# A change to a kernel

A Trainium2 kernel in raw Bass. Each change is traced through the code before it is run; then its result is given, and at the end why.

## The inputs

From the reference program:

~~~python
D_MODEL = 1024
BATCH = 1
SEQ = 1024
DEPTH = 2
N_A_LAYERS = DEPTH // 2
N_B_LAYERS = DEPTH - N_A_LAYERS
M_HEADS = 4
M_V_DIM = D_MODEL // M_HEADS
M_QK_DIM = M_V_DIM // 2
M_CHUNK = 128
GATE_CAP = 15.0
M_IN_DIM = 2 * M_HEADS * M_QK_DIM + 2 * D_MODEL + 2 * M_HEADS
A_HEADS = 16
A_KV_HEADS = 4
A_GROUP = A_HEADS // A_KV_HEADS
A_HEAD_DIM = 64
WINDOW = 128
ROPE_DIM = A_HEAD_DIM // 4
ROPE_THETA = 500000.0
D_FF = 4 * D_MODEL
DEEPNORM_ALPHA = (2 * DEPTH) ** 0.25
DEEPNORM_BETA = (8 * DEPTH) ** -0.25
LN_EPS = 1e-5
RMS_EPS = 1e-6
N_MOD = 6
kernel_name = "yoco_mlstm_swa_sink_hybrid"
F32 = jnp.float32
_drawn_inputs = setup_inputs
def setup_inputs(seed: int = 0) -> dict:
    key = jax.random.key(seed)
    ks = jax.random.split(key, 24)
    nrm = jax.random.normal
    D = D_MODEL
    kv_dim = A_KV_HEADS * A_HEAD_DIM
    x = nrm(ks[0], (BATCH, SEQ, D), F32)
    c = nrm(ks[1], (BATCH, D), F32)
    offsets = jax.random.randint(ks[2], (BATCH, 1), 0, 1024, dtype=jnp.int32)
    positions = offsets + jnp.arange(SEQ, dtype=jnp.int32)[None, :]
    ada_w = nrm(ks[3], (DEPTH, D, N_MOD * D), F32) * (0.1 * D ** -0.5)
    ada_b = nrm(ks[4], (DEPTH, N_MOD * D), F32) * 0.01
    kv_ada_w = nrm(ks[5], (D, 2 * D), F32) * (0.1 * D ** -0.5)
    kv_ada_b = nrm(ks[6], (2 * D,), F32) * 0.01
    a_w_in = nrm(ks[7], (N_A_LAYERS, D, M_IN_DIM), F32) * D ** -0.5
    b_i = nrm(ks[8], (N_A_LAYERS, M_HEADS), F32) * 0.01
    b_f = jnp.linspace(3.0, 6.0, M_HEADS, dtype=F32)[None, :] + nrm(ks[9], (N_A_LAYERS, M_HEADS), F32) * 0.01
    a_b_gates = jnp.concatenate([b_i, b_f], axis=-1)
    a_norm_w = 1.0 + 0.02 * nrm(ks[10], (N_A_LAYERS, D), F32)
    a_w_out = nrm(ks[11], (N_A_LAYERS, D, D), F32) * (D ** -0.5 * DEEPNORM_BETA)
    w_k = nrm(ks[12], (D, kv_dim), F32) * D ** -0.5
    w_v = nrm(ks[13], (D, kv_dim), F32) * (D ** -0.5 * DEEPNORM_BETA)
    w_kv = jnp.concatenate([w_k, w_v], axis=-1)
    b_w_q = nrm(ks[14], (N_B_LAYERS, D, A_HEADS * A_HEAD_DIM), F32) * D ** -0.5
    b_sinks = nrm(ks[15], (N_B_LAYERS, A_HEADS), F32) * 0.5
    b_w_o = nrm(ks[16], (N_B_LAYERS, A_HEADS * A_HEAD_DIM, D), F32) * ((A_HEADS * A_HEAD_DIM) ** -0.5 * DEEPNORM_BETA)
    mlp_w_up = nrm(ks[17], (DEPTH, D, D_FF), F32) * D ** -0.5
    mlp_w_down = nrm(ks[18], (DEPTH, D_FF, D), F32) * (D_FF ** -0.5 * DEEPNORM_BETA)
    ln_g = 1.0 + 0.02 * nrm(ks[19], (2 * DEPTH, D), F32)
    ln_b = 0.02 * nrm(ks[20], (2 * DEPTH, D), F32)
    return {"x": x, "c": c, "positions": positions, "ada_w": ada_w, "ada_b": ada_b,
            "kv_ada_w": kv_ada_w, "kv_ada_b": kv_ada_b, "a_w_in": a_w_in, "a_b_gates": a_b_gates,
            "a_norm_w": a_norm_w, "a_w_out": a_w_out, "w_kv": w_kv, "b_w_q": b_w_q,
            "b_sinks": b_sinks, "b_w_o": b_w_o, "mlp_w_up": mlp_w_up, "mlp_w_down": mlp_w_down,
            "ln_g": ln_g, "ln_b": ln_b}
def setup_inputs(seed=0):
    import zlib
    import numpy as np
    out = dict(_drawn_inputs(seed))
    spreads = {}
    factors = {'ada_b': 4.497,
     'kv_ada_w': 4.989,
     'kv_ada_b': 30.505,
     'a_norm_w': 26.567,
     'b_sinks': 38.656}
    for name, (base, spread) in spreads.items():
        noise = np.random.default_rng([zlib.crc32(name.encode()), seed]).standard_normal(out[name].shape)
        drawn = base * np.exp(spread * noise) if base else spread * noise
        out[name] = __import__('jax').numpy.asarray(drawn.astype(out[name].dtype))
    for name, factor in factors.items():
        out[name] = (out[name] * factor).astype(out[name].dtype)
    return out
~~~

## The kernel

This version passes the check below. Parts that the changes do not touch are left out, as marked.

~~~python
import math
from contextlib import ExitStack
import numpy as np
import concourse.bass as bass
from concourse import mybir
F32 = mybir.dt.float32
F32R = mybir.dt.float32r
I32 = mybir.dt.int32
ALU = mybir.AluOpType
ACT = mybir.ActivationFunctionType
P = 128
S = 1024
D = 1024
DFF = 4 * D
T = S // P
K = D // P
HALF = 512
H = 4
DV = D // H
# ... lines 20 to 23 left out
HD = 64
# ... lines 25 to 28 left out
CAP = 15.0
# ... lines 30 to 39 left out
CHUNKS = DFF // HALF
# ... lines 41 to 46 left out
RING = 3
# ... lines 48 to 65 left out
    before = [x for x in range(w) if slot_of(x) == slot_of(w)]
# ... lines 67 to 178 left out
LATE = {1: (108,), 2: (109,), 7: (110, 111), 9: (112,), 10: (113,)}
def build(nc, stream, early, xt, x, consts, out):
    ctx = ExitStack()
    def sb(name, shape, dt=F32, where=ctx):
        return where.enter_context(nc.sbuf_tensor(name, shape, dt))
    def sem(name):
        return ctx.enter_context(nc.semaphore(name))
    with ctx:
        resid = sb("resid", [P, T, H * (DV + 1)])
        with ExitStack() as a:
            early_place = sb("early_place", [P, 8 * D], where=a)
            u_whole = sb("u_whole", [P, K, S], where=a)
        uhi = sb("uhi", [P, K, S], F32R)
        ulo = sb("ulo", [P, K, S], F32R)
        whi = sb("whi", [P, SLOTS, D], F32R)
        wlo = sb("wlo", [P, SLOTS, D], F32R)
        stage = sb("stage", [P, 2, D])
        scratch = sb("scratch", [P, 2, HALF])
        acc = sb("acc", [P, D])
        mods = sb("mods", [P, NVEC, K])
        mulv = sb("mulv", [P, 5, K])
        addv = sb("addv", [P, 5, K])
        fcols = sb("fcols", [P, 7, K])
# ... lines 202 to 208 stand in the diff
        rstd = sb("rstd", [P, 2, 1])
        nmr = sb("nmr", [P, 2, 1])
        sumsq, factor, mean = stats[:, 1, 4:4 + H], stats[:, 1, 0:H], stats[:, 0, H:2 * H]
        with ExitStack() as a:
            cstate = sb("cstate", [P, H, DV + 1], where=a)
        gate_row = sb("gate_row", [P, H * (DV + 1)])
        with ExitStack() as a:
            negm = sb("negm", [HC, P], where=a)
            winter = sb("winter", [HC, P], where=a)
            cols = sb("cols", [P, 5, HC], where=a)
        with ExitStack() as a:
            squares = sb("squares", [P, DV], where=a)
        with ExitStack() as a:
            rope = sb("rope", [P, T, 2 * ROT], where=a)
            angle = sb("angle", [P, T, RH], where=a)
            turns = sb("turns", [P, T, RH], where=a)
            sinks = sb("sinks", [P, AH], where=a)
            posi = sb("posi", [P, T], I32, where=a)
        small = sb("small", [P, 416])
        with ExitStack() as a:
# ... lines 229 to 243 stand in the diff
            hhi = sb("hhi", [P, 4, S], F32R, where=a)
            with ExitStack() as b:
                h_whole = sb("h_whole", [P, 4, S], where=b)
            hlo = sb("hlo", [P, 4, S], F32R, where=a)
        with ExitStack() as a:
            kt = sb("kt", [P, 2, S], where=a)
            vv = sb("vv", [P, T, 4 * HD], where=a)
            probs = sb("probs", [P, 3, GROUP, 2 * P], where=a)
            mask = sb("mask", [P, 2 * P], where=a)
            rtmp = sb("rtmp", [P, 2, 8, ROT], where=a)
            att = sb("att", [P, 2, 6, 2 * GROUP], where=a)
        aux = sb("aux", [P, 8 * D])
        ps = ctx.enter_context(nc.psum_tensor("ps", [P, 8, HALF], F32))
        M = RING
        X = RING + 1
        rows_dram = nc.dram_tensor("rows_dram", (2, HC, P), F32, kind="Internal").ap()
        resid_dram = nc.dram_tensor("resid_dram", (T, P, D), F32, kind="Internal").ap()
        stage_loaded = [sem("stage_loaded0"), sem("stage_loaded1")]
        early_in = [[sem(f"early_in{vec}_{k}") for k in range(K)] for vec in range(2)]
        mod_bias_in = sem("mod_bias_in")
        shift_sums = sem("shift_sums")
        first_mod = sem("first_mod")
        u_made_by_act = sem("u_made_by_act")
# ... lines 267 to 274 left out
        consts_in = sem("consts_in")
# ... lines 276 to 285 left out
        gate_e = sem("gate_e")
        gate_v = sem("gate_v")
# ... lines 288 to 344 left out
        def fr(ap):
            return ap.bitcast(F32)
# ... lines 347 to 351 left out
            def mark(self, ins):
                ins.then_inc(self.sem, 1)
                self.n += 1
                self.eng.wait_ge(self.sem, self.n)
# ... lines 356 to 367 left out
        def gate_tanh(nh, t):
            if nh == 0:
                return scratch[:, t % 2, :]
            return (dmat[:] if t % 2 == 0 else ktok[:, 1]).rearrange("p h n -> p (h n)")
        def probs_of(n):
            if n % 4 < 3:
                return probs[:, n % 4]
            return scratch[:].rearrange("p a (g k) -> p (a g) k", k=2 * P)
        def loaded(eng, n, i=0, per=0):
            eng.wait_ge(stage_loaded[n % 2], 16 * (n // 2 + 1) + 8 * per * i)
        block = ctx.enter_context(nc.Block())
        @block.sync
        def _(sp):
            sp.dma_start(cs[:, 0, :], consts["c"]).then_inc(c_in, 16)
            for vec in range(2):
                for k in range(K):
                    sp.dma_start(early_chunk(vec, k),
                                 early[2 * vec + k // 4][:, k % 4 * D:(k % 4 + 1) * D]).then_inc(early_in[vec][k], 16)
            for k in range(K):
                if k < 2:
                    sp.dma_start(stage[:, k, :], stream[k]).then_inc(stage_loaded[k], 16)
                sp.dma_start(resid[:, k, 0:S], xt[k]).then_inc(xt_in[k], 16)
            with sp.Fori(1, N_LOADS // 2) as i:
                for b in range(2):
                    sp.wait_ge(loads_used, 2 * i + (b - 1))
                    sp.dma_start(stage[:, b, :], stream[2 * i + b]).then_inc(stage_loaded[b], 16)
            for t in range(T):
                sp.wait_ge(final_ready, t + 1)
                sp.dma_start(out[t * P:(t + 1) * P, :], resid[:, t, 0:D]).then_inc(stored, 16)
            sp.wait_ge(stored, 16 * T)
        @block.gpsimd
        def _(pool):
# ... lines 400 to 406 stand in the diff
            def chunk_rows(w, c, dst, landed):
                src = rows_dram[w].rearrange("(h t) n -> t h n", t=T)[c]
                pool.dma_start(dst, src.partition_broadcast(P)).then_inc(landed, 16)
            def fetch_rows(c):
                if c:
                    pool.wait_ge(s_ready, c)
                chunk_rows(1, c, decay_rows[:].rearrange("p (h n) -> p h n", h=H), winter_in)
                chunk_rows(0, c, dmat[:], negm_in)
            def mask_decay(c):
                pool.wait_ge(d_ready, c + 1)
                pool.affine_select(out=dmat[:], in_=dmat[:], compare_op=ALU.is_ge, fill=0.0, base=0,
                                   pattern=[[0, H], [1, P]], channel_multiplier=-1).then_inc(d_masked, 1)
            for c in range(2):
                fetch_rows(c)
                mask_decay(c)
            for c in range(T):
                if c + 2 < T:
                    fetch_rows(c + 2)
                pool.wait_ge(ms_ready, c + 1)
                pool.tensor_tensor(mean, mean, neghalf[:], ALU.pow).then_inc(rms_ready, 1)
                if c + 2 < T:
                    mask_decay(c + 2)
            pool.wait_ge(num_done, H * T)
            pool.wait_ge(state_done, H * (T - 1))
            for t in range(T):
                pool.dma_start(resid[:, t, 0:D], x[t * P:(t + 1) * P, :]).then_inc(x_in, 16)
# ... lines 433 to 442 left out
            def spill(t):
                pool.wait_ge(xhat_ready, T + t + 1)
                pool.dma_start(resid_dram[t], resid[:, t, 0:D]).then_inc(spilled, 16)
# ... lines 446 to 467 left out
                pool.wait_ge(den_ready, n + 1)
                pool.tensor_tensor(probs_of(n)[:, :, lo:], probs_of(n)[:, :, lo:],
                                   att[:, p % 2, 5, 4 * r:4 * r + 4].unsqueeze(2).to_broadcast([P, GROUP, 2 * P - lo]),
                                   ALU.mult).then_inc(p_scaled, 1)
            for p in range(PAIRS):
                for r in range(2):
                    scale_probs(2 * p + r)
                t = p + 1 - T
                if 0 <= t < T:
                    pool.wait_ge(scores, 2 * (T + t) + 2)
                    if t:
                        pool.wait_ge(resid_in, 16 * t)
                    pool.dma_start(resid[:, t, 0:D], resid_dram[t]).then_inc(resid_in, 16)
            pool.wait_ge(pv_done, UNITS)
            pool.wait_ge(h_written, 2 * T)
            load_rows(2)
            for t in range(T):
                norm_scale(2, t)
            pool.wait_ge(h_written, 3 * T)
            load_rows(3)
            for t in range(T):
                norm_scale(3, t)
        @block.scalar
# ... lines 491 to 497 stand in the diff
            act.activation(cs[:, 1, :], cs[:, 0, :], ACT.Exp, scale=-1.0).then_inc(gate_e, 1)
            def split(n, w, i=0, per=0):
                if is_scaled(w):
                    act.wait_ge(scaled, SCALED_BEFORE[n] + 1 + 4 * i)
                else:
                    loaded(act, n, i, per)
                former = former_in_slot(w)
                if former is not None:
                    if early_release(former):
                        act.wait_ge(released, early_release(former))
                    else:
                        act.wait_ge(group_done, groups_through(former) + 24 * i)
                act.activation(whi[:, slot_of(w), :], stage[:, n % 2, :], ACT.Copy).then_inc(hi_ready, 1)
            def splits(*blocks):
                for w in blocks:
                    split(NUMBER["w", w], w)
            splits(0)
            for k in range(K):
                if k == 1:
                    splits(1)
                act.wait_ge(first_mod, 1 if k < 2 else 2)
                act.wait_ge(xt_in[k], 16)
                act.activation(resid[:, k, HALF:S], resid[:, k, HALF:S], ACT.Identity, scale=mulv[:, 0, k:k + 1],
                               bias=addv[:, 0, k:k + 1]).then_inc(u_made_by_act, 1)
# ... lines 522 to 529 stand in the diff
                    g = FIRST["qk"] + 2 * n + half
                    act.wait_ge(group_done, g + 1)
                    act.activation(qk[:, 4 * half:4 * half + 4, n * P:(n + 1) * P],
                                   ps[:, g % RING, :].rearrange("p (c t) -> p c t", c=4), ACT.Copy,
                                   scale=1.0 if n < H else 1.0 / math.sqrt(P)).then_inc(act_evac, 1)
            evac_qk(0)
# ... lines 536 to 542 stand in the diff
            act.wait_ge(gate_v, 4)
            act.activation(gt[:, 2, 0:HC], gt[:, 1, HC:2 * HC], ACT.Exp, scale=-1.0).then_inc(gate_e, 1)
            act.wait_ge(gate_v, 5)
            act.activation(gt[:, 3, 0:HC], gt[:, 2, HC:2 * HC], ACT.Ln).then_inc(gate_e, 1)
            splits(7)
            evac_qk(2)
            splits(8)
            evac_qk(3)
            splits(9)
            evac_qk(4)
            splits(10)
            row = scratch[0:HC].rearrange("p a (b n) -> p (a b) n", n=P)
            act.wait_ge(gate_v, 10)
            act.activation(winter[:], row[:, 4, :], ACT.Exp, scale=-1.0, bias=m_prev_col)
            act.activation(row[:, 5, :], row[:, 3, :], ACT.Exp, bias=negm[:, P - 1:P])
            act.activation(row[:, 6, :], row[:, 7, :], ACT.Exp, scale=-1.0).then_inc(gate_e, 1)
            for n, w in ((5, 11), (6, 12), (7, 13)):
                evac_qk(n)
                splits(w)
            splits(14, 15, 16, 17)
            def decays(c):
                act.wait_ge(negm_in, 16 * (c + 1))
                for h in range(H):
                    last = act.activation(dmat[:, h, :], dmat[:, h, :], ACT.Exp,
                                          bias=cols[:, 0, h * T + c:h * T + c + 1])
                last.then_inc(d_ready, 1)
            def keys_by_token(c):
# ... lines 570 to 572 left out
                for h in range(H):
                    last = act.activation(ktok[:, c % 2, h, :], ps[:, X + 1, h * P:(h + 1) * P], ACT.Copy,
# ... lines 575 to 581 left out
            def head_out(c, h):
                at = h % 2 * HALF + h // 2 * DV
                return qk[:, c, at:at + DV]
# ... lines 585 to 590 left out
            for c in range(T):
# ... lines 592 to 608 left out
                for h in range(H):
                    act.activation(head_out(c, h), head_out(c, h), ACT.Copy,
                                   scale=factor[:, h:h + 1]).then_inc(hs_ready, 1)
                evac_o(0, c)
            def make_u(event, t, mul, add):
                cut = slice(t * P, (t + 1) * P)
                act.wait_ge(tr_done, 2 * (event + t) + 1)
                for k in range(4):
                    last = act.activation(u_whole[:, k, cut], ps[:, X + 2 * (t % 2), k * P:(k + 1) * P],
# ... lines 618 to 620 left out
                for j in range(2):
                    act.wait_ge(tr_taken[j], event + t + 1)
                    act.activation(uhi[:, 4 * j:4 * j + 4, cut], u_whole[:, 4 * j:4 * j + 4, cut],
                                   ACT.Copy).then_inc(ut_hi, 1)
            def make_gate_row(g):
                for half in range(2):
                    act.wait_ge(group_done, g + half + 1)
                    act.activation(gate_row[:, half * HALF:(half + 1) * HALF], ps[:, (g + half) % RING, :],
                                   ACT.Identity, bias=ones[:, 0:1]).then_inc(act_evac, 1)
            def scale_rows(j, *rows):
                act.wait_ge(rows_in, 32 * (j + 1))
                for row in rows:
                    last = act.activation(row, row, ACT.Copy, scale=ALPHA)
                last.then_inc(rows_ready, 1)
            def make_xhat(ln, t):
                act.wait_ge(ln_ready, T * ln + t + 1)
                act.activation(resid[:, t, 0:D], resid[:, t, 0:D], ACT.Identity,
# ... lines 638 to 663 left out
            def mlp_up(first, w0, load0, h0, i=0, per=0):
                for u in range(8):
                    f, half = UP[u]
                    cut = slice(half * HALF, (half + 1) * HALF)
# ... lines 668 to 670 left out
                    act.activation(hhi[:, f, cut], h_whole[:, f, cut], ACT.Copy).then_inc(h_hi, 1)
# ... lines 672 to 689 left out
            def evac_kt(t):
                act.wait_ge(kt_done, t + 1)
                act.activation(kt[:, :, t * P:(t + 1) * P],
                               ps[:, M, 0:2 * P].rearrange("p (m n) -> p m n", m=2), ACT.Copy).then_inc(kt_evac, 1)
# ... lines 694 to 707 left out
            def take_q(nh, t):
                g = QUERY_GROUP["t", nh, t]
                act.wait_ge(group_done, g + 1)
                act.activation(resid[:, t, nh * HALF:(nh + 1) * HALF], ps[:, g % RING, :], ACT.Copy,
# ... lines 712 to 723 left out
            def take_pt(n):
# ... lines 725 to 727 left out
                for j in range(1 if n // 2 % T == 0 else 0, 2):
                    last = act.activation(probst[:, j, :], ps[:, X + 1 + j, :], ACT.Copy)
                last.then_inc(p_taken, 1)
            def out_hi(p):
# ... lines 732 to 735 left out
                act.activation(uhi[:, 4 * m:4 * m + 4, b * P:(b + 1) * P],
                               ps[:, X + 3, :].rearrange("p (k n) -> p k n", k=4), ACT.Copy).then_inc(at_hi, 1)
# ... lines 738 to 753 left out
                    take_q(*((1, p - 2) if p >= 2 else (0, T - 2 + p)))
                if p == T:
                    take_q(1, T - 2)
                    take_q(1, T - 1)
                splits(*LATE.get(p, ()))
            splits(114, 115)
            for t in range(T):
                make_xhat(2, t)
                if t == 1:
                    scale_rows(2, lnrows[:])
                if t == 3:
                    make_gate_row(FIRST["gf1"])
                if t == 4:
                    splits(116, 117)
                if t >= LAG:
                    make_u(TR_LN2, t - LAG, mulv[:, 4, :], addv[:, 4, :])
            for t in range(T - LAG, T):
                make_u(TR_LN2, t, mulv[:, 4, :], addv[:, 4, :])
            with act.Fori(0, end) as i:
                mlp_up(FIRST["mlp1"], W_MLP1, LOADS_MLP1, 8 * CHUNKS, i, 8)
            mlp_up(FIRST["mlp1"] + 24 * end, W_MLP1 + 8 * end, LOADS_MLP1 + 8 * end, 8 * CHUNKS + 8 * end)
            for t in range(T):
                make_xhat(3, t)
        @block.vector
# ... lines 778 to 783 stand in the diff
            step.mark(v.reciprocal(cs[:, 1, :], cs[:, 1, :]))
            step.mark(v.tensor_tensor(cs[:, 0, :], cs[:, 0, :], cs[:, 1, :], ALU.mult))
            def ada(n, k, i=0, per=0):
                loaded(v, n, i, per)
                if k == 0:
                    ins = v.tensor_scalar(acc[:], stage[:, n % 2, :], cs[:, 0, 0:1], None, ALU.mult)
                else:
                    v.wait_ge(loads_used, n + per * i)
                    ins = v.scalar_tensor_tensor(acc[:], stage[:, n % 2, :], cs[:, 0, k:k + 1], acc[:],
                                                 ALU.mult, ALU.add)
                ins.then_inc(loads_used, 1)
            def adas(vec, ks=range(K)):
                for k in ks:
                    if k == 0 and vec:
                        v.wait_ge(sum_done, vec - 1)
                    ada(NUMBER["ada", vec, k], k)
            def take_mod(vec, i=0):
                v.wait_ge(sum_done, (vec if vec else 1) + i)
                dst = mods[:, vec + i, :]
                v.tensor_tensor(dst, ps[:, M, 0:K], dst, ALU.add).then_inc(sum_read, 1)
            def scale(n, w, i=0, per=0):
                if is_scaled(w):
                    loaded(v, n, i, per)
                    src = stage[:, n % 2, :]
                    gate = gate_row[:, 0:D]
                    if W_OUT <= w < W_MLP0 or W_OP <= w < W_MLP1:
                        nh = (w - W_OUT if w < W_MLP0 else w - W_OP) // 4
                        src = src.rearrange("p (k n) -> p k n", k=2)
                        gate = gate[:, nh * HALF:(nh + 1) * HALF].unsqueeze(1).to_broadcast([P, 2, HALF])
                    v.tensor_tensor(src, src, gate, ALU.mult).then_inc(scaled, 1)
            def low(n, w, i=0, per=0):
                v.wait_ge(hi_ready, WEIGHTS_BEFORE[n] + 1 + 8 * i)
                v.tensor_tensor(wlo[:, slot_of(w), :], stage[:, n % 2, :], fr(whi[:, slot_of(w), :]),
                                ALU.subtract).then_inc(loads_used, 1)
# ... lines 818 to 830 left out
            def first_u(k):
                v.wait_ge(xt_in[k], 16)
                v.tensor_scalar(resid[:, k, 0:HALF], resid[:, k, 0:HALF], mulv[:, 0, k:k + 1], addv[:, 0, k:k + 1],
                                ALU.mult, ALU.add).then_inc(u_made, 1)
            def first_low(k):
                v.wait_ge(u_hi, k + 1)
                v.tensor_tensor(ulo[:, k, :], resid[:, k, 0:S], fr(uhi[:, k, :]), ALU.subtract).then_inc(u_ready, 1)
            def early_part(vec, k, cut=slice(0, D)):
# ... lines 839 to 849 left out
            for k in range(4):
                early_part(SH_M0, k)
            v.wait_ge(mod_bias_in, 16)
            take_mod(SC_M0)
            v.wait_ge(sum_read, 1)
            step.mark(v.tensor_scalar(mulv[:, 0, :], mods[:, SC_M0, :], 1.0, None, ALU.add))
            for k in range(4, K - 1):
                early_part(SH_M0, k)
            for half in range(2):
                early_part(SH_M0, K - 1, slice(half * HALF, (half + 1) * HALF))
            def take_shift(part, cols):
                v.wait_ge(shift_sums, part + 1)
                v.tensor_tensor(addv[:, 0, cols], ps[:, X + part, cols], mods[:, SH_M0, cols],
                                ALU.add).then_inc(first_mod, 1)
            take_shift(0, slice(0, 2))
            v.wait_ge(first_mod, 1)
            first_u(0)
            preps(0)
            first_u(1)
            take_shift(1, slice(2, K))
            v.wait_ge(first_mod, 2)
            for k in range(K):
                first_low(k)
                if k == 0:
# ... lines 874 to 895 stand in the diff
            v.tensor_scalar(gt[:, 1, HC:2 * HC], log, -1.0, None, ALU.mult).then_inc(gate_v, 1)
            preps(7)
            row = scratch[0:HC].rearrange("p a (b n) -> p (a b) n", n=P)
            v.memset(row[:, 7, :], 0.0)
            v.wait_ge(gate_m, 3)
            step.mark(v.tensor_copy(row[:, 0:2, :], ps[0:HC, M, 0:2 * P].rearrange("p (a n) -> p a n", a=2)))
            step.mark(v.tensor_tensor_scan(row[:, 2, :], row[:, 1, :], row[:, 7, :], 0.0, ALU.add, ALU.add))
            step.mark(v.tensor_tensor(row[:, 3, :], row[:, 0, :], row[:, 2, :], ALU.subtract))
            v.tensor_tensor_scan(row[:, 4, :], row[:, 3, :], row[:, 3, :], MASKED, ALU.max,
                                 ALU.max).then_inc(gate_v, 1)
            preps(8)
            adas(G_M0, range(2))
            ends, sums = gt[0:1, 3, 0:HC], gt[0:1, 3, HC:2 * HC]
            m_row, m_prev = gt[0:1, 2, 0:HC], gt[0:1, 2, HC:2 * HC]
            v.wait_ge(gate_m, 4)
            step.mark(v.tensor_copy(gt[0:1, 3, :], ps[0:1, M, 0:2 * HC]))
            step.mark(v.tensor_tensor(sums, ends, sums, ALU.add))
            for h in range(H):
                part = slice(h * T, (h + 1) * T)
                step.mark(v.tensor_tensor_scan(m_row[:, part], ends[:, part], sums[:, part], 0.0,
                                               ALU.add, ALU.max))
            step.mark(v.memset(m_prev, 0.0))
            v.tensor_copy(m_prev.rearrange("p (h t) -> p h t", t=T)[:, :, 1:T],
                          m_row.rearrange("p (h t) -> p h t", t=T)[:, :, 0:T - 1]).then_inc(gate_v, 1)
# ... lines 920 to 922 left out
            step.mark(v.tensor_copy(m_prev_col, ps[0:HC, M, 0:1]))
            step.mark(v.tensor_scalar(row[:, 4, :], row[:, 4, :], m_prev_col, None, ALU.max))
            v.tensor_scalar(negm[:], row[:, 4, :], -1.0, None, ALU.mult).then_inc(gate_v, 1)
            v.tensor_tensor(row[:, 7, :], row[:, 2, :], row[:, 4, :], ALU.add).then_inc(gate_v, 1)
# ... lines 927 to 930 left out
            v.tensor_copy(cols[:], ps[:, M, 0:5 * HC].rearrange("p (a n) -> p a n", a=5)).then_inc(gate_v, 1)
            v.memset(resid[:].rearrange("p t (h n) -> p t h n", h=H)[:, :, :, DV:DV + 1], 1.0)
            preps(11, 12, 13)
            take_mod(G_M0)
            def evac_v(nh, t):
                g = FIRST["v"] + T * nh + t
                v.wait_ge(group_done, g + 1)
                dst = resid[:, t, :].rearrange("p (h n) -> p h n", h=H)[:, 2 * nh:2 * nh + 2, 0:DV]
                v.tensor_copy(dst, ps[:, g % RING, :].rearrange("p (h n) -> p h n", h=2)).then_inc(dve_evac, 1)
            def weigh(c):
# ... lines 941 to 946 left out
                v.tensor_tensor(qk[:, c, H * P:2 * H * P], ps[:, X, :],
# ... lines 948 to 973 left out
            def take_raw(c, pair):
# ... lines 975 to 977 left out
                v.tensor_copy(r[:, 2 * pair:2 * pair + 2], ps[:, X + 2:X + 4, DV])
                v.tensor_copy(two_heads(c, pair), ps[:, X + 2:X + 4, 0:DV]).then_inc(raw_ready, 1)
            def update(c, h):
                if c < T - 1:
                    v.wait_ge(state_done, H * c + h + 1)
                    v.scalar_tensor_tensor(cstate[:, h, :], cstate[:, h, :],
                                           cols[:, 4, h * T + c:h * T + c + 1],
                                           ps[:, M, 0:DV + 1], ALU.mult, ALU.add).then_inc(c_updated, 1)
# ... lines 986 to 1018 left out
            def diagonal(vec):
                v.wait_ge(sum_read, vec)
                for k in range(K):
                    last = v.tensor_scalar(acc[:, k * P:(k + 1) * P], ident[:], mods[:, vec, k:k + 1], None,
# ... lines 1023 to 1026 left out
            def take_u(event, t, mul, add):
                cut = slice(t * P, (t + 1) * P)
                v.wait_ge(tr_done, 2 * (event + t) + 2)
                for k in range(4):
                    src = ps[:, X + 2 * (t % 2) + 1, k * P:(k + 1) * P]
# ... lines 1032 to 1037 left out
            def make_lo(event, t):
                for j in range(2):
                    v.wait_ge(ut_hi, 2 * (event + t) + j + 1)
                    cut = slice(t * P, (t + 1) * P)
                    v.tensor_tensor(ulo[:, 4 * j:4 * j + 4, cut], u_whole[:, 4 * j:4 * j + 4, cut],
                                    fr(uhi[:, 4 * j:4 * j + 4, cut]), ALU.subtract).then_inc(ut_ready, 1)
# ... lines 1044 to 1060 left out
            def norm(ln, t):
# ... lines 1062 to 1064 left out
                for half in range(2):
                    step.mark(v.bn_stats(stats[:, j, 6 * half:6 * half + 6],
                                         resid[:, t, half * HALF:(half + 1) * HALF]))
                v.bn_aggr(moments[:, j, :], stats[:, j, :]).then_inc(moments_ready, 1)
            def add_out(g, t, nh, alpha):
                v.wait_ge(group_done, g + 1)
                dst = resid[:, t, nh * HALF:(nh + 1) * HALF]
# ... lines 1072 to 1115 left out
            def affine(ln, t):
                v.wait_ge(rows_ready, ln + 1)
                step.mark(v.tensor_tensor(resid[:, t, 0:D], resid[:, t, 0:D], lnrows[:, 0, :], ALU.mult))
                v.tensor_tensor(resid[:, t, 0:D], resid[:, t, 0:D], lnrows[:, 1, :], ALU.add).then_inc(h_written, 1)
# ... lines 1120 to 1122 left out
            def mlp_chunk(first, w0, load0, h0, i=0, per=0, with_ada=False, tail=None, residual=None):
                for u in range(8):
                    f, half = UP[u]
                    cut = slice(half * HALF, (half + 1) * HALF)
# ... lines 1127 to 1133 left out
                    v.tensor_tensor(hlo[:, f, cut], q, fr(hhi[:, f, cut]), ALU.subtract).then_inc(h_ready, 1)
# ... lines 1135 to 1139 left out
                for d in range(16):
# ... lines 1141 to 1147 left out
                    dst = resid[:, t, nh * HALF:(nh + 1) * HALF]
# ... lines 1149 to 1217 left out
            def rotate_q(nh, t):
# ... lines 1219 to 1221 left out
                dst = resid[:, t, nh * HALF:(nh + 1) * HALF].rearrange("p (h d) -> p h d", d=HD)
# ... lines 1223 to 1225 left out
            def maxima(p, half):
# ... lines 1227 to 1230 left out
                for r in range(2):
                    for gg in range(2):
                        g = 2 * half + gg
                        k, head = GROUP * r + g, GROUP * (2 * m + r) + g
                        last = v.tensor_tensor_reduce(probs_of(2 * p + r)[:, g, lo:],
                                                      ps[:, M + r, gg * 2 * P + lo:(gg + 1) * 2 * P],
# ... lines 1237 to 1244 left out
            def totals(n):
                p, cut = n // 2, slice(n % 2 * GROUP, (n % 2 + 1) * GROUP)
# ... lines 1247 to 1250 left out
            def out_lo(p):
                m, b = p // T, p % T
                cut = slice(b * P, (b + 1) * P)
                v.wait_ge(at_hi, p + 1)
                v.tensor_tensor(ulo[:, 4 * m:4 * m + 4, cut], ps[:, X + 3, :].rearrange("p (k n) -> p k n", k=4),
                                fr(uhi[:, 4 * m:4 * m + 4, cut]), ALU.subtract).then_inc(at_ready, 1)
            def affine_kv(t):
                v.wait_ge(resid_in, 16 * (t + 1))
                v.wait_ge(rows_ready, 2)
                step.mark(v.tensor_tensor(resid[:, t, 0:D], resid[:, t, 0:D], lnrows[:, 1, :], ALU.mult))
                v.tensor_tensor(resid[:, t, 0:D], resid[:, t, 0:D], acc[:], ALU.add).then_inc(h_written, 1)
# ... lines 1262 to 1322 left out
            def final(t):
                v.wait_ge(xhat_ready, 3 * T + t + 1)
                tile = resid[:, t, 0:D]
# ... lines 1326 to 1336 left out
        def _(pe):
# ... lines 1338 to 1343 left out
            def sum_vector(vec, i=0, load=None, per=0):
# ... lines 1345 to 1349 left out
                for k in range(K):
                    last = pe.matmul(ps[:, M, k:k + 1], acc[:, k * P:(k + 1) * P], ones[:, 0:1], start=True, stop=True)
                last.then_inc(sum_done, 1)
            def sum_shift(part, blocks):
                for k in blocks:
                    pe.wait_ge(early_sum, 2 * K + (0 if k < K // 2 else 1))
                    last = pe.matmul(ps[:, X + part, k:k + 1], gate_row[:, k * P:(k + 1) * P], ones[:, 0:1], start=True,
# ... lines 1357 to 1367 left out
            def by_token(g, w0, t, part=(0, 1, 2, 3)):
                for j in part:
# ... lines 1370 to 1375 left out
                    for kk in range(2):
                        k = 2 * j + kk
                        cut, col = slice(t * P, (t + 1) * P), slice(kk * HALF, (kk + 1) * HALF)
                        last = product(ps[:, g % RING, :], uhi[:, k, cut], ulo[:, k, cut], whi[:, s, col],
# ... lines 1380 to 1384 left out
            def last_two(g, w0):
                for n in range(2):
                    wait_evac(pe, g + n)
                for j in range(4):
                    s = slot_of(w0 + j)
                    for n in range(2):
                        cut = slice((T - 2 + n) * P, (T - 1 + n) * P)
                        for kk in range(2):
                            k, col = 2 * j + kk, slice(kk * HALF, (kk + 1) * HALF)
                            last = product(ps[:, (g + n) % RING, :], uhi[:, k, cut], ulo[:, k, cut], whi[:, s, col],
# ... lines 1395 to 1399 left out
            def transpose_tile(event, t, src, by_pairs=False):
                for j in range(2):
# ... lines 1402 to 1404 left out
                    for k in range(4):
                        at = k // 2 * HALF + j * DV + k % 2 * P if by_pairs else (4 * j + k) * P
                        last = pe.transpose(ps[:, X + n % 4, k * P:(k + 1) * P], src[:, at:at + P], ident[:])
                    last.then_inc(tr_done, 1)
            pe.wait_ge(gate_v, 1)
# ... lines 1410 to 1412 left out
            def first_groups():
                for k in range(K):
                    pe.wait_ge(u_ready, k + 1)
                    for g in range(RING):
                        n, half = divmod(g, 2)
                        if k == 0 and half == 0:
                            need(n)
                        cut, col = slice(half * HALF, (half + 1) * HALF), slice(k * P, (k + 1) * P)
                        s = slot_of(n)
                        last = product(ps[:, g, :], whi[:, s, col], wlo[:, s, col], uhi[:, k, cut], ulo[:, k, cut],
                                       start=(k == 0), stop=(k == K - 1))
                        if k == K - 1:
                            last.then_inc(group_done, 1)
            def qk_head(n, halves=(0, 1)):
                need(n)
                for half in halves:
                    g = FIRST["qk"] + 2 * n + half
                    wait_evac(pe, g)
                    cut = slice(half * HALF, (half + 1) * HALF)
                    s = slot_of(n)
                    for k in range(K):
                        col = slice(k * P, (k + 1) * P)
                        last = product(ps[:, g % RING, :], whi[:, s, col], wlo[:, s, col], uhi[:, k, cut],
# ... lines 1436 to 1456 stand in the diff
            for j in range(2):
                last = pe.transpose(ps[0:HC, M, j * P:(j + 1) * P], gt[:, 1, j * HC:(j + 1) * HC], ident[:])
            last.then_inc(gate_m, 1)
            qk_head(3)
            row = scratch[0:HC].rearrange("p a (b n) -> p (a b) n", n=P)
            pe.wait_ge(gate_v, 7)
            for j, r in enumerate((2, 4)):
                last = pe.matmul(ps[0:1, M, j * HC:(j + 1) * HC], row[:, r, P - 1:P], ident[0:HC, 0:HC],
                                 start=True, stop=True)
            last.then_inc(gate_m, 1)
            qk_head(4)
            pe.wait_ge(gate_v, 8)
# ... lines 1469 to 1475 stand in the diff
                      start=True, stop=True).then_inc(gate_m, 1)
            for n in (6, 7):
                qk_head(n)
            pe.wait_ge(gate_v, 11)
            sum_vector(G_M0)
            def scores_and_keys(c):
                if c:
                    pe.wait_ge(s_ready, c)
                else:
                    pe.wait_ge(act_evac, 16)
                for h in range(H):
                    last = pe.matmul(ps[:, X, h * P:(h + 1) * P], qk[:, c, (H + h) * P:(H + h + 1) * P],
                                     qk[:, c, h * P:(h + 1) * P], start=True, stop=True)
                last.then_inc(s_made, 1)
                if c:
                    pe.wait_ge(ktok_ready, c)
                for h in range(H):
                    last = pe.transpose(ps[:, X + 1, h * P:(h + 1) * P], qk[:, c, (H + h) * P:(H + h + 1) * P],
                                        ident[:])
                last.then_inc(k_turned, 1)
            for nh in range(2):
                for t in range(T):
                    g = FIRST["v"] + T * nh + t
# ... lines 1499 to 1504 left out
            def numerators(c, pair):
# ... lines 1506 to 1509 left out
                for h in (2 * pair, 2 * pair + 1):
                    val = resid[:, c, h * (DV + 1):(h + 1) * (DV + 1)]
                    last = pe.matmul(ps[:, X + 2 + h % 2, 0:DV + 1], qk[:, c, (H + h) * P:(H + h + 1) * P], val,
                                     start=True, stop=(c == 0))
                    if c:
                        pe.wait_ge(c_updated, H * (c - 1) + h + 1)
                        last = pe.matmul(ps[:, X + 2 + h % 2, 0:DV + 1], qk[:, c, h * P:(h + 1) * P],
                                         cstate[:, h, :], start=False, stop=True)
                    last.then_inc(num_done, 1)
            def state(c, h):
                if c < T - 1:
# ... lines 1521 to 1523 left out
                    val = resid[:, c, h * (DV + 1):(h + 1) * (DV + 1)]
                    pe.matmul(ps[:, M, 0:DV + 1], ktok[:, c % 2, h, :], val, start=True,
# ... lines 1526 to 1560 left out
            def normed(event, ln, t):
                pe.wait_ge(xhat_ready, T * ln + t + 1)
                transpose_tile(event, t, resid[:, t, :])
# ... lines 1564 to 1574 left out
            def mlp_chunk(first, w0, load0, h0, i=0, per=0, with_ada=False, tail=None, head=None):
                for u in range(8):
# ... lines 1577 to 1582 left out
                    cut = slice(half * HALF, (half + 1) * HALF)
                    for k in range(K):
                        col = slice(k * P, (k + 1) * P)
                        last = product(ps[:, g % RING, :], whi[:, f % 2, col], wlo[:, f % 2, col],
                                       uhi[:, k, cut], ulo[:, k, cut], start=(k == 0), stop=(k == K - 1))
# ... lines 1588 to 1592 left out
                for d in range(16):
# ... lines 1594 to 1598 left out
                    cut, col = slice(t * P, (t + 1) * P), slice(nh * HALF, (nh + 1) * HALF)
# ... lines 1600 to 1614 left out
            def k_transposed(t):
# ... lines 1616 to 1620 left out
                for m in range(2):
                    last = pe.transpose(ps[:, M, m * P:(m + 1) * P], probs[:, t % 3, 0, m * P:(m + 1) * P], ident[:])
                last.then_inc(kt_done, 1)
            def q_input(t):
                pe.wait_ge(xhat_ready, T + t + 1)
                transpose_tile(TR_Q, t, resid[:, t, :])
# ... lines 1627 to 1644 left out
            def turn_q(nh, t):
# ... lines 1646 to 1648 left out
                for j in range(4):
                    last = pe.transpose(ps[:, g % RING, j * P:(j + 1) * P],
                                        resid[:, t, (4 * nh + j) * P:(4 * nh + j + 1) * P], ident[:])
                last.then_inc(group_done, 1)
            def make_scores(p, half):
# ... lines 1654 to 1658 left out
                for gg in range(2):
                    g = 2 * half + gg
                    for r in range(2):
                        part, at = slice(r * HD, (r + 1) * HD), gg * 2 * P
                        last = pe.matmul(ps[:, M + r, at + lo:at + 2 * P],
                                         resid[part, b, (4 * m + g) * P:(4 * m + g + 1) * P],
                                         kt[part, m, (b - 1) * P + lo:(b + 1) * P], start=True, stop=True)
                last.then_inc(scores, 1)
            def turn_p(n):
# ... lines 1668 to 1670 left out
                for j in range(1 if n // 2 % T == 0 else 0, 2):
                    for g in range(GROUP):
                        last = pe.transpose(ps[:, X + 1 + j, g * P:(g + 1) * P],
                                            probs_of(n)[:, g, j * P:(j + 1) * P], ident[:])
                last.then_inc(p_t, 1)
            def make_pv(n):
# ... lines 1677 to 1681 left out
                u, first, at = 2 * m + half, (1 if b == 0 else 0), half * 2 * P
                for j in range(first, 2):
                    turned = probst[:, j, :].rearrange("p (a r q) -> p a r q", a=2, r=2)
                    for r in range(2):
                        last = pe.matmul(ps[r * HD:(r + 1) * HD, X + 3, at:at + 2 * P],
# ... lines 1687 to 1734 left out
def arrange(inputs):
# ... lines 1736 to 1738 left out
    where = [(0, 1), (0, 0), (0, 2), (0, 3), (0, 4), (0, 5), (1, 0), (1, 1), (2, 0), (2, 1), (2, 2), (2, 3), (2, 4),
             (2, 5)]
    def by_feature(rows):
        return np.ascontiguousarray(np.stack(rows).reshape(len(rows), K, P).transpose(2, 0, 1))
# ... lines 1743 to 1745 left out
    def half_blocks(w):
        n = w.shape[1] // HALF
        return w.reshape(4, 2, P, n, HALF).transpose(3, 0, 2, 1, 4).reshape(4 * n, P, D)
# ... lines 1749 to 1759 left out
    for n, x in enumerate(ORDER):
        stream[n] = blocks[x[1]] if x[0] == "w" else ada[where[x[1]][0]][x[2], :, where[x[1]][1]]
# ... lines 1762 to 1764 left out
    return {
# ... lines 1766 to 1769 left out
        "pair_sum": np.tile(np.eye(8, dtype=np.float32), (2, 1)),
        "ident": np.eye(P, dtype=np.float32),
        "mod_bias": by_feature([bias[m][r] for m, r in where]),
        "fcols": by_feature([*f["ln_g"][0:3], *f["ln_b"][0:3], f["a_norm_w"][0]]),
        "c": np.ascontiguousarray(f["c"][0].reshape(K, P).T),
        "gate_w": np.ascontiguousarray(a_in[:, 2 * nq + 2 * D:].reshape(K, P, 8).transpose(1, 0, 2).reshape(P, K * 8)),
# ... lines 1776 to 1781 left out
        "mask": np.where((j > i) & (j <= i + P), 0.0, MASKED).astype(np.float32),
# ... lines 1783 to 1794 left out
~~~

## The check

Each version is built for the chip and then run in the instruction-level simulator with its race detector on. The run must end, and the outputs must be finite and agree with the reference within bounds. A version can fail by a data race, a semaphore race, a deadlock, NaN or inf, wrong values, a read of memory that it has not written, or a refusal by the build. The simulator fills memory that was never written with NaN and refuses most reads of bytes that still belong to an earlier tile.

## Change 1, to the kernel above

~~~diff
--- before.py
+++ after.py
@@ -202,7 +202,7 @@
         ident = sb("ident", [P, P])
         ones = sb("ones", [P, 1])
         cs = sb("cs", [P, 2, K])
-        pair_sum = sb("pair_sum", [16, 8])
+        picked = sb("picked", [P, 2, 8])
         stats = sb("stats", [P, 2, 12])
         moments = sb("moments", [P, 2, 2])
         neghalf = sb("neghalf", [P, H])
@@ -229,15 +229,13 @@
             dmat = sb("dmat", [P, H, P], where=a)
             ktok = sb("ktok", [P, 2, H, P], where=a)
             with ExitStack() as b:
-                gw = sb("gw", [P, K, 8], where=b)
-                gws = sb("gws", [P, K, 16], F32R, where=b)
+                gw = sb("gw", [P, K, 32], where=b)
                 gt = sb("gt", [P, 4, 2 * HC], where=b)
             decay_rows = sb("decay_rows", [P, H * P], where=a)
         m_prev_col = gt[0:HC, 3, 0:1]
         with ExitStack() as a:
             probst = sb("probst", [P, 2, HALF], where=a)
         lnrows = sb("lnrows", [P, 2, D])
-        sb("pad", [P, 8])
         with ExitStack() as a:
             qk = sb("qk", [P, T, D], where=a)
         with ExitStack() as a:
@@ -400,7 +398,7 @@
             step = Steps(pool, pool_step)
             step.mark(pool.memset(neghalf[:], -0.5))
             pool.wait_ge(gate_v, 11)
-            pool.wait_ge(gate_e, 7)
+            pool.wait_ge(gate_e, 6)
             for w, src in enumerate((negm, winter)):
                 pool.dma_start(rows_dram[w], src[:]).then_inc(rows_out, 16)
             pool.wait_ge(rows_out, 32)
@@ -491,7 +489,7 @@
         def _(act):
             act.dma_start(mods[:], consts["mod_bias"]).then_inc(mod_bias_in, 16)
             for dst, name in ((ident[:], "ident"), (fcols[:], "fcols"),
-                              (pair_sum[:], "pair_sum"), (gw[:], "gate_w")):
+                              (gw[:, :, 0:8], "gate_w")):
                 act.dma_start(dst, consts[name]).then_inc(consts_in, 16)
             act.dma_start(gt[:, 0, :], consts["gate_b"].partition_broadcast(P)).then_inc(consts_in, 16)
             act.wait_ge(c_in, 16)
@@ -522,8 +520,6 @@
                 act.wait_ge(u_made, k + 1)
                 act.wait_ge(u_made_by_act, k + 1)
                 act.activation(uhi[:, k, :], resid[:, k, 0:S], ACT.Copy).then_inc(u_hi, 1)
-            act.wait_ge(consts_in, 80)
-            act.activation(gws[:, :, 0:8], gw[:], ACT.Copy).then_inc(gate_e, 1)
             splits(2, 3)
             def evac_qk(n, halves=(0, 1)):
                 for half in halves:
@@ -536,7 +532,7 @@
             evac_qk(1, (0,))
             splits(4, 5, 6)
             act.wait_ge(gate_m, 1)
-            act.activation(scratch[0:16], ps[0:16, X:X + 2, :], ACT.Copy).then_inc(gate_e, 1)
+            act.activation(scratch[:, 0, :], ps[:, X, :], ACT.Copy).then_inc(gate_e, 1)
             evac_qk(1, (1,))
             act.wait_ge(gate_v, 3)
             act.activation(gt[:, 2, :], gt[:, 1, :], ACT.Tanh, scale=1.0 / CAP).then_inc(gate_e, 1)
@@ -778,6 +774,7 @@
         def _(v):
             step = Steps(v, dve_step)
             v.memset(ones[:], 1.0).then_inc(gate_v, 1)
+            v.memset(gw[:, :, 8:32], 0.0)
             v.wait_ge(gate_e, 1)
             v.wait_ge(c_in, 16)
             step.mark(v.tensor_scalar(cs[:, 1, :], cs[:, 1, :], 1.0, None, ALU.add))
@@ -874,22 +871,28 @@
                     preps(1)
                 if k + 2 < K:
                     first_u(k + 2)
-            v.wait_ge(gate_e, 2)
-            v.tensor_tensor(gws[:, :, 8:16], gw[:], fr(gws[:, :, 0:8]), ALU.subtract).then_inc(gate_v, 1)
+            v.wait_ge(consts_in, 64)
+            step.mark(v.memset(picked[:], 0.0))
+            for half in range(2):
+                rows = slice(64 * half, 64 * half + 64)
+                at = 64 * half
+                last = v.tensor_tensor(picked[rows, half, :], ident[rows, at:at + 8], ident[rows, at + 32:at + 40],
+                                       ALU.add)
+            last.then_inc(gate_v, 1)
             preps(2, 3, 4, 5, 6)
             v.wait_ge(gate_m, 2)
             v.tensor_tensor(gt[:, 1, :].rearrange("p (g t) -> p g t", t=T),
                             ps[:, M, 0:T * 8].rearrange("p (t g) -> p g t", g=8),
                             gt[:, 0, :].rearrange("p (g t) -> p g t", t=T), ALU.add).then_inc(gate_v, 1)
+            v.wait_ge(gate_e, 3)
+            v.tensor_scalar(gt[:, 1, :], gt[:, 2, :], CAP, None, ALU.mult).then_inc(gate_v, 1)
             v.wait_ge(gate_e, 4)
-            v.tensor_scalar(gt[:, 1, :], gt[:, 2, :], CAP, None, ALU.mult).then_inc(gate_v, 1)
-            v.wait_ge(gate_e, 5)
             e, e1, rest, log = gt[:, 2, 0:HC], gt[:, 2, HC:2 * HC], gt[:, 3, HC:2 * HC], gt[:, 3, 0:HC]
             v.tensor_scalar(e1, e, 1.0, None, ALU.add).then_inc(gate_v, 1)
             v.wait_ge(gate_v, 5)
             step.mark(v.tensor_scalar(rest, e1, -1.0, None, ALU.add))
             step.mark(v.tensor_tensor(rest, e, rest, ALU.subtract))
-            v.wait_ge(gate_e, 6)
+            v.wait_ge(gate_e, 5)
             step.mark(v.reciprocal(e1, e1))
             step.mark(v.tensor_tensor(rest, rest, e1, ALU.mult))
             step.mark(v.tensor_tensor(log, log, rest, ALU.add))
@@ -1436,21 +1439,20 @@
                                        ulo[:, k, cut], start=(k == 0), stop=(k == K - 1))
                     last.then_inc(group_done, 1)
             first_groups()
-            pe.wait_ge(consts_in, 80)
+            pe.wait_ge(consts_in, 64)
             pe.wait_ge(first_mod, 2)
             pe.wait_ge(gate_v, 2)
-            for half in range(2):
-                cut = slice(half * HALF, (half + 1) * HALF)
-                for k in range(K):
-                    pe.matmul(ps[0:16, X + half, :], gws[:, k, :], uhi[:, k, cut], start=(k == 0), stop=False)
-                    last = pe.matmul(ps[0:16, X + half, :], gws[:, k, :], ulo[:, k, cut], start=False,
-                                     stop=(k == K - 1))
+            for k in range(K):
+                for half in range(2):
+                    at = 32 * (k % 2 + 2 * half)
+                    last = pe.matmul(ps[at:at + 32, X, :], gw[:, k, :], resid[:, k, half * HALF:(half + 1) * HALF],
+                                     start=(k < 2), stop=(k >= K - 2))
             last.then_inc(gate_m, 1)
             qk_head(1, (1,))
-            pe.wait_ge(gate_e, 3)
-            for t in range(T):
-                last = pe.matmul(ps[:, M, t * 8:(t + 1) * 8], scratch[0:16, t // 4, t % 4 * P:(t % 4 + 1) * P],
-                                 pair_sum[:], start=True, stop=True)
+            pe.wait_ge(gate_e, 2)
+            for t in range(T):
+                last = pe.matmul(ps[:, M, t * 8:(t + 1) * 8], scratch[:, 0, t % 4 * P:(t % 4 + 1) * P],
+                                 picked[:, t // 4, :], start=True, stop=True)
             last.then_inc(gate_m, 1)
             qk_head(2)
             pe.wait_ge(gate_v, 6)
@@ -1469,7 +1471,7 @@
             pe.matmul(ps[0:HC, M, 0:1], gt[0:1, 2, HC:2 * HC], ones[0:1, 0:1], start=True,
                       stop=True).then_inc(gate_m, 1)
             qk_head(5)
-            pe.wait_ge(gate_e, 7)
+            pe.wait_ge(gate_e, 6)
             for j, src in enumerate((row[:, 3, :], winter[:], row[:, 5, :], row[:, 6, :])):
                 pe.transpose(ps[:, M, j * HC:(j + 1) * HC], src, ident[0:HC, 0:HC])
             pe.matmul(ps[:, M, 4 * HC:5 * HC], winter[:, P - 1:P].to_broadcast([HC, P]), ident[0:HC, 0:HC],
~~~

### Trace

1. Hunks in order.
 - `pair_sum` [16, 8] becomes `picked` [P, 2, 8].
 - `gw` grows to [P, K, 32]. `gws` and `pad` go.
 - Pool waits `gate_e` 6, not 7.
 - Act loads `gw[:, :, 0:8]` and drops the `pair_sum` load.
 - Act drops the `gws` copy, its `consts_in` 80 wait and one `gate_e` increment.
 - Act copies `ps[:, X, :]` into `scratch[:, 0, :]`.
 - Vector zeroes `gw[:, :, 8:32]`, waits `consts_in` 64, builds `picked`, and waits `gate_e` 3, 4, 5.
 - PE runs 16 fp32 matmuls into four 32-partition strips of bank X, then eight with `picked`. Its waits become `consts_in` 64 and `gate_e` 2 and 6.

2. SBUF layout. Per partition, `pair_sum` took 32 bytes and `picked` takes 2·8·4 = 64. `pad` took 8·4 = 32 and is gone, so everything after `lnrows` keeps its address. The inner stack held 256 + 512 + `gt`. With HC = H·T = 32, `gt` is 4·64·4 = 1024, so the sum was 1792. It is now 1024 + 1024 = 2048. `decay_rows` over the same place is 512·4 = 2048. With `dmat` 2048 and `ktok` 4096 the stack reaches 8192 bytes as before, exactly what `lnrows` covers. There is no growth.

3. Is `decay_rows` written while `gw` or `gt` is live? Pool writes it after `gate_v` 11, `gate_e` 6 and `rows_out` 32. PE reads `gw` before `gate_m` 1, and the chain through Act's copy, `gate_m` 2 and the gates ends in `gate_v` 11. The last printed `gt` readers are the `m_prev` matmul, whose `gate_m` increment precedes `gate_v` 11, and the vector and Act uses of `m_prev_col`, which come before `gate_v` 11 and `gate_e` 6. The wider `gw` stays inside that window.

4. `gate_e` counts. Act now increments at Exp of `cs` (1), the scratch copy (2), Tanh (3), Exp (4), Ln (5) and the last of the three `row`/`winter` activations (6). Vector waits 1 for `cs`, 3 before reading `gt[:, 2, :]` after Tanh, 4 before `e1`, and 5 before `reciprocal(e1, e1)`, which overwrites Ln's input. PE waits 2 before reading scratch and 6 before `winter`. Pool waits 6. Every printed wait names its producer.

5. `gate_v` counts. `ones` makes 1, and the new `gw` memset adds nothing. The second `picked` add makes 2, where the `gws` subtraction stood. The gate bias sum makes 3, the capped value 4, `e1` 5. Later numbers do not move. PE's `gate_v` 2 wait needs vector past `consts_in` 64 and the `first_low` loop, neither of which needs PE's gate matmuls. No cycle appears here.

6. `consts_in`. The loads are ident, fcols, `gate_w` and `gate_b`: 4·16 = 64, and both printed waits ask for 64, the full total, so no partial count can satisfy them. Removing Act's wait also removed the path by which vector learned that `gate_b` had landed in `gt[:, 0, :]`. Does vector still learn it? Yes: `v.wait_ge(consts_in, 64)` stands before that read. Waits on left-out lines cannot be checked.

7. Who writes all of `gw`? Columns 0:8 come by DMA and 8:32 by vector's memset, so the two writers touch disjoint bytes. PE waits `consts_in` 64 for the first. The memset carries no increment, but `gate_v` 2 comes from a later vector instruction, after several `step.mark` waits. The Trainium skill's page on VectorE gives that engine a strict FIFO queue and says a following op normally starts only once the pipe has emptied. Its warning about a stale read concerns consecutive dependent ops; here many waited ops lie between. The reader is covered.

8. The `gate_w` load's shape: the host array is (P, 64) and the old target was `gw[:]` of [P, 8, 8]. The new target has the same logical [P, 8, 8] shape and element order with a step of 32. The lines that declare `consts` are left out. The element count agrees.

9. Is `resid` still u when PE reads it? `first_groups` waits `u_ready` to 8. Each `u_ready` comes from `first_low`, which waits `u_hi`, and Act's `u_hi` waits `u_made` and `u_made_by_act`. So both halves of all eight blocks are final. The next printed write, `v.memset(resid[:]...)`, stands after vector has waited on gate results fed by these matmuls. It cannot overtake the read.

10. The strips. k = 0: `at` 0 and 64, start. k = 1: 32 and 96, start. k = 3: 32 and 96, accumulate. k = 6: 0 and 64, stop. k = 7: 32 and 96, stop. Each start clears only its own quadrant: the Trainium skill's page on PSUM says the zero region is the bank times the quadrants written. Four open groups in bank X are therefore independent. The TensorE page allows column tiles at 0/32/64/96, and different column tiles may use one bank on disjoint partitions. Both operands are F32, moving width 512, one bank. Output 96:128 stays inside the memory.

11. Could bank X still be in use? `sum_shift` wrote X and X+1, and vector's `take_shift` read them before `first_mod` 2, which PE awaits. Act reads X after `gate_m` 1, while PE's `qk_head(1, (1,))` writes a RING bank.

12. Does Act's 128-partition read meet unwritten PSUM? Each matmul has 32 output columns, 24 of them from zeroed weights, so all 128 rows are written and finite. The copy fills `scratch[:, 0, :]` on all partitions, so the 128-row contraction has no NaN to multiply by zero.

13. The selection. Half 0, rows 0:64, picks row p to gate p and row 32+p to gate p. Half 1 picks 64+p and 96+p. The other rows are zeroed by the memset, which `step.mark` completes first. For t = 0 scratch columns 0:128 and half 0 give the even and odd k sums of tokens 0..127; t = 3 uses columns 384:512; t = 7 uses columns 384:512 and half 1, tokens 896..1023. Inputs and output of each add start at the same partition, 0 or 64. PE reads `picked` after `gate_v` 2.

14. Scratch reuse. Vector's memset of `row[:, 7, :]` hits `scratch[:, 1, 384:512]`, which the new matmuls no longer read. Rows 0 to 3 are written after `gate_m` 3, so PE's eight matmuls are done.

15. Weighing: counts, layout, coverage and arithmetic all close, and plain fp32 operands replace the hi/lo split of weights and activations, so the values should hold. The riskiest access is the four-strip accumulation in bank X, closed by `start=(k < 2)` with one quadrant per strip. What remains open is a left-out wait on `consts_in` or a builder rule on the strip at 96. The forecast is a pass.

Verdict before the run: it passes the check (chance of passing: 80 in 100).

### Result

The version passed the check. It also gave the right result on a Trainium2 chip.

## Why change 1 passed

A near version failed with a data race:

~~~text
PsumBankConflict: PSUM bank conflict (core 0): PE WRITE(ps) and the earlier PE WRITE(ps) both use PSUM bank 3, partitions 0-31, and nothing orders them: the earlier instruction is PE instruction #132 and engine PE is only synchronized with PE instructions through #104. PSUM collision: two Tensor Engine matmuls from different row tiles (stationary operands at SBUF partitions 0 and 64, tiling mode 64x128) write the same PSUM bank quadrant (partitions 0-127 and 0-127) without ordering. The PE array runs different row tiles of one tiling mode concurrently; on trn2 this is NRT error 1004 (PSUM_COLLISION) at 4 or more fp32 columns per matmul and silently wrong sums at 1-2 columns.
[cut]
~~~

From that version to this one:

~~~diff
--- before.py
+++ after.py
@@ -203,5 +203,5 @@
         ones = sb("ones", [P, 1])
         cs = sb("cs", [P, 2, K])
-        picked = sb("picked", [P, 8])
+        picked = sb("picked", [P, 2, 8])
         stats = sb("stats", [P, 2, 12])
         moments = sb("moments", [P, 2, 2])
@@ -237,5 +237,4 @@
             probst = sb("probst", [P, 2, HALF], where=a)
         lnrows = sb("lnrows", [P, 2, D])
-        sb("pad", [P, 8])
         with ExitStack() as a:
             qk = sb("qk", [P, T, D], where=a)
@@ -874,7 +873,11 @@
                     first_u(k + 2)
             v.wait_ge(consts_in, 64)
-            step.mark(v.tensor_tensor(picked[:], ident[:, 0:8], ident[:, 32:40], ALU.add))
-            step.mark(v.tensor_tensor(picked[:], picked[:], ident[:, 64:72], ALU.add))
-            v.tensor_tensor(picked[:], picked[:], ident[:, 96:104], ALU.add).then_inc(gate_v, 1)
+            step.mark(v.memset(picked[:], 0.0))
+            for half in range(2):
+                rows = slice(64 * half, 64 * half + 64)
+                at = 64 * half
+                last = v.tensor_tensor(picked[rows, half, :], ident[rows, at:at + 8], ident[rows, at + 32:at + 40],
+                                       ALU.add)
+            last.then_inc(gate_v, 1)
             preps(2, 3, 4, 5, 6)
             v.wait_ge(gate_m, 2)
@@ -1449,7 +1452,6 @@
             pe.wait_ge(gate_e, 2)
             for t in range(T):
-                rows = slice(t // 4 * 64, t // 4 * 64 + 64)
-                last = pe.matmul(ps[:, M, t * 8:(t + 1) * 8], scratch[rows, 0, t % 4 * P:(t % 4 + 1) * P],
-                                 picked[rows, :], start=True, stop=True)
+                last = pe.matmul(ps[:, M, t * 8:(t + 1) * 8], scratch[:, 0, t % 4 * P:(t % 4 + 1) * P],
+                                 picked[:, t // 4, :], start=True, stop=True)
             last.then_inc(gate_m, 1)
             qk_head(2)
~~~

The easiest place to break is the last PE loop that the change rewrites, where eight matmuls write disjoint columns of one bank, `ps[:, M, t * 8:(t + 1) * 8]`, with M = RING = 3.

The near version read `scratch[rows, 0, ...]` and `picked[rows, :]` with `rows` starting at partition 0 for t = 0 to 3 and at 64 for t = 4 to 7. Those are two row tiles writing the same bank over partitions 0-127. The message names bank 3 and stationary starts 0 and 64; the pair is likely from this loop, such as t = 3 and t = 4.

The rule comes from the message and from the Trainium skill's PSUM page: different row tiles may not write one bank at the same time, even at different columns, and software must order them. At 8 columns the message gives error 1004.

This version contracts all 128 partitions each time: `scratch[:, 0, ...]` against `picked[:, t // 4, :]`. No row tiling remains in this loop. The half is chosen by zeros instead: `v.memset(picked[:], 0.0)`, then one add per half of the partitions. The four strips in bank X also use full 128-row operands, so they are column tiles in different quadrants, each with its own start.

The trace in hindsight. Steps 10, 12 and 13 decided it, through the strips, the 128-row contraction and the zeroed halves. None asks whether the eight matmuls are row tiles sharing bank 3, the hazard the near run shows, so that risk was closed only in passing.

Step 7 is false in "page on VectorE gives that engine a strict FIFO queue": the strict FIFO statement stands on the PSUM and TensorE pages; the VectorE page gives the drain between ops. The conclusion still holds.

Step 6 is false in "removed the path by which vector learned that `gate_b` had landed": PE's own `consts_in` wait, 80 before and 64 now, still reaches vector through `gate_m` 2, which vector awaits before it reads `gt[:, 0, :]`. The read was covered either way.

Step 12 is false in "32 output columns": each matmul has 32 stationary columns, which give 32 output partitions of 512 columns. All 128 rows are still written.

Step 13 leaves out that the first `picked` add carries no increment; only the second feeds `gate_v` 2.

The counts 64, six and eleven recount correctly. The result settles step 15's open doubts: no left-out `consts_in` wait broke, and the strip at 96 was accepted. Steps 6 and 8 leaned on left-out lines.

To carry over. When a matmul contracts only part of the partitions, compare the operands' start partitions across all matmuls into the same bank: different row tiles of one tiling mode that write the same bank quadrant collide there even at disjoint columns, unless something orders them. Zeros in a full 128-row operand can make the same selection without row tiles.
